# A change to a kernel

A Trainium2 kernel in raw Bass. Each change is traced through the code before it is run; then its result is given, and at the end why.

## The inputs

From the reference program:

~~~python
D_MODEL = 1024
BATCH = 1
SEQ = 512
DEPTH = 1
CHUNK = 64
D_MIX = D_MODEL
HGRN_WIDTH = D_MIX // 2
HGRN_EXPAND = 128
HGRN_HEADS = HGRN_WIDTH // HGRN_EXPAND
HGRN_DK = HGRN_EXPAND
HGRN_DV = HGRN_WIDTH // HGRN_HEADS
ATTN_WIDTH = D_MIX - HGRN_WIDTH
ATTN_HEAD_DIM = 64
ATTN_HEADS = ATTN_WIDTH // ATTN_HEAD_DIM
LEFT_CHUNKS = 8
BAND = (LEFT_CHUNKS + 1) * CHUNK
MAX_REL = 128
N_REL = 2 * MAX_REL + 1
N_GROUPS = 4
EXPERTS_PER_GROUP = 8
N_EXPERTS = N_GROUPS * EXPERTS_PER_GROUP
EXPERT_FF = D_MODEL // 4
TOP_K = 2
EPS = 1e-6
IN_SPLITS = [HGRN_WIDTH, 2 * HGRN_WIDTH, 3 * HGRN_WIDTH, 4 * HGRN_WIDTH,
             4 * HGRN_WIDTH + ATTN_WIDTH, 4 * HGRN_WIDTH + 2 * ATTN_WIDTH]
IN_COLS = 4 * HGRN_WIDTH + 3 * ATTN_WIDTH
kernel_name = "hymba_style_hgrn2_band_attn_hier_moe"
_drawn_inputs = setup_inputs
def setup_inputs(seed: int = 0) -> dict:
    key = jax.random.key(seed)
    ks = jax.random.split(key, 16)
    f32 = jnp.float32
    nrm = lambda k, shape, s: jax.random.normal(k, shape, f32) * s
    return {
        "x": nrm(ks[0], (BATCH, SEQ, D_MODEL), 1.0),
        "norm_mix_w": 1.0 + nrm(ks[1], (DEPTH, D_MODEL), 0.02),
        "w_in": nrm(ks[2], (DEPTH, D_MODEL, IN_COLS), D_MODEL ** -0.5),
        "hgrn_lower_bounds": nrm(ks[3], (DEPTH, HGRN_WIDTH), 0.5),
        "hgrn_gnorm_w": 1.0 + nrm(ks[4], (DEPTH, HGRN_WIDTH), 0.02),
        "attn_rel_bias": nrm(ks[5], (DEPTH, ATTN_HEADS, N_REL), 0.1),
        "attn_norm_w": 1.0 + nrm(ks[6], (DEPTH, ATTN_WIDTH), 0.02),
        "w_out": nrm(ks[7], (DEPTH, D_MIX, D_MODEL), D_MIX ** -0.5),
        "norm_ffn_w": 1.0 + nrm(ks[8], (DEPTH, D_MODEL), 0.02),
        "moe_w_group": nrm(ks[9], (DEPTH, D_MODEL, N_GROUPS), D_MODEL ** -0.5),
        "moe_w_expert": nrm(ks[10], (DEPTH, D_MODEL, N_EXPERTS), D_MODEL ** -0.5),
        "moe_w1": nrm(ks[11], (DEPTH, N_EXPERTS, D_MODEL, EXPERT_FF), D_MODEL ** -0.5),
        "moe_w3": nrm(ks[12], (DEPTH, N_EXPERTS, D_MODEL, EXPERT_FF), D_MODEL ** -0.5),
        "moe_w2": nrm(ks[13], (DEPTH, N_EXPERTS, EXPERT_FF, D_MODEL), EXPERT_FF ** -0.5),
        "final_norm_w": 1.0 + nrm(ks[14], (D_MODEL,), 0.02),
    }
def setup_inputs(seed=0):
    import zlib
    import numpy as np
    out = dict(_drawn_inputs(seed))
    spreads = {}
    factors = {'hgrn_gnorm_w': 9.393, 'final_norm_w': 8.257, 'attn_norm_w': 5.348, 'norm_ffn_w': 3.992}
    for name, (base, spread) in spreads.items():
        noise = np.random.default_rng([zlib.crc32(name.encode()), seed]).standard_normal(out[name].shape)
        drawn = base * np.exp(spread * noise) if base else spread * noise
        out[name] = __import__('jax').numpy.asarray(drawn.astype(out[name].dtype))
    for name, factor in factors.items():
        out[name] = (out[name] * factor).astype(out[name].dtype)
    return out
~~~

## The kernel

This version passes the check below. Parts that the changes do not touch are left out, as marked.

~~~python
from contextlib import ExitStack
import numpy as np
import concourse.bass as bass
from concourse import mybir
ALU = mybir.AluOpType
ACT = mybir.ActivationFunctionType
AX_X = mybir.AxisListType.X
F32 = mybir.dt.float32
I32 = mybir.dt.int32
U32 = mybir.dt.uint32
P = 128
T = 512
D = 1024
NT = T // P
KD = D // P
HW_ = 512
RH = 4
AH, AD = 8, 64
NREL = 257
# ... lines 20 to 32 stand in the diff
ARENA = 52800
GROUPS = ["f", "q", "v", "ak", "aq", "av", "g"]
GROUP_COL = {"q": 0, "f": 512, "v": 1024, "g": 1536, "aq": 2048, "ak": 2560, "av": 3072}
# ... lines 36 to 42 left out
        for half in range(2):
# ... lines 44 to 72 left out
        kind, i = step[0], step[1]
# ... lines 74 to 94 left out
def steps_after_recurrence():
# ... lines 96 to 107 left out
    for i in range(NT):
        at = 8 * i + 10
# ... lines 110 to 114 left out
        after = outs + 8
# ... lines 116 to 133 left out
def trunk(nc, x, w_in, w_out, rel_ext, vecs, w_route, norm_ffn, norm_final, w1, w3, w2, consts, out):
    ctx = ExitStack()
    with ctx:
        def sem(name):
            return ctx.enter_context(nc.semaphore(name))
        arena = ctx.enter_context(nc.sbuf_tensor("arena", [P, ARENA], F32))
        idx = ctx.enter_context(nc.sbuf_tensor("idx", [P, NCH], U32))
        pos_u = ctx.enter_context(nc.sbuf_tensor("pos_u", [P, NCH], U32))
        top_idx = ctx.enter_context(nc.sbuf_tensor("top_idx", [P, 16], U32))
        ctl = ctx.enter_context(nc.sbuf_tensor("ctl", [1, NE * (3 + MORE)], I32))
        PS = [ctx.enter_context(nc.psum_tensor(f"bank{b}", [P, 512], F32)) for b in range(8)]
        def part(at, size):
            return arena[:, at:at + size]
        xs = part(0, 4096).rearrange("p (i d) -> p i d", i=NT)
# ... lines 148 to 154 stand in the diff
        xn = [part(R + 2048, 1024), part(R + 3072, 1024)]
        kdT = part(R, 1536).rearrange("p (c n) -> p c n", c=3)
# ... lines 157 to 161 left out
        Q, K, S = 30720, 32768, 34816
# ... lines 163 to 166 left out
        Sasm = part(S, 2048).rearrange("p (b t) -> p b t", t=P)
        mixT = [part(K + 1024 * b, 1024).rearrange("p (k t) -> p k t", k=KD) for b in range(2)]
        h2T = [part(S + 1024 * b, 1024).rearrange("p (k t) -> p k t", k=KD) for b in range(2)]
        acc = part(36864, 512)
        V_, AQ, AK, AV = 37376, 39424, 41472, 43520
        vtok = part(V_, 2048).rearrange("p (c n) -> p c n", c=NT)
        h2tok = [part(V_, 1024), part(V_ + 1024, 1024)]
# ... lines 174 to 191 stand in the diff
        sm = 49664 + C_END + V_END + KD * 36 + 4
        small_at = [sm]
        def small(n):
            at = small_at[0]
            small_at[0] += n
            assert small_at[0] <= ARENA
            return part(at, n)
        ident, upper, ones_, iota = (cst[:, c:c + P] for c in (C_ID, C_UP, C_ONE, C_IOTA))
# ... lines 200 to 202 left out
        ebl = small(16)
        oss, ors = small(16), small(16)
        mx, rden = small(8), small(8)
        nmx, den, ams, ars = ([small(8) for b in range(2)] for n in range(4))
# ... lines 207 to 214 stand in the diff
        lg, gpad, gm8, goh, em, em8 = part(RW, 36), part(RW + 36, 8), part(RW + 44, 8), part(RW + 52, 4), part(RW + 56, 32), part(RW + 88, 8)
# ... lines 216 to 231 stand in the diff
        taken = [sem(f"bank_taken{b}") for b in range(8)]
        act_step, dve_step, pool_step = sem("act_step"), sem("dve_step"), sem("pool_step")
        x_sq, xn_done = sem("x_squares"), sem("xn_done")
        zprep_a, zprep_v = sem("gate_terms_act"), sem("gate_terms_dve")
        lv_sub, lv_exp, lv_mul = sem("level_diff"), sem("level_exp"), sem("level_operands")
        sasm_done = sem("scores_placed")
        o_sq, o_root, o_kept = sem("o_squares"), sem("o_root"), sem("o_kept")
        pr_max, pr_exp, pt_pe = sem("row_max"), sem("probs_exp"), sem("probs_transposed")
        at_ms, at_root, at_done = sem("att_squares"), sem("att_root"), sem("att_done")
# ... lines 241 to 252 stand in the diff
        def bank(name):
            return PS[PLAN[name][0]]
# ... lines 255 to 261 left out
        def wait_filled(eng, *name):
            b, n = PLAN[name]
            eng.wait_ge(filled[b], n + 1)
            return PS[b]
        def take(ins, *name):
            ins.then_inc(taken[PLAN[name][0]], 1)
        def wait_taken(eng, *name):
            b, n = PLAN[name]
            eng.wait_ge(taken[b], n + 1)
# ... lines 271 to 277 left out
        def expert_views(s):
            w = wslot[s]
            w13 = w[:, 0:2 * W13].rearrange("p (m k f) -> p m k f", m=2, k=KD)
# ... lines 281 to 286 stand in the diff
            chain(eng.tensor_scalar(u, in_, 1.0 / n, EPS, ALU.mult, ALU.add))
            chain(eng.tensor_scalar(y.bitcast(I32), u.bitcast(I32), -0.5, float(0x5F3759DF), ALU.mult, ALU.add))
            for step in range(3):
                chain(eng.tensor_tensor(w, y, y, ALU.mult))
# ... lines 291 to 298 left out
        def _(sp):
            def win(g, n):
                b = GROUP_BUF[g]
                sp.dma_start(ring[b], w_in_d[:, :, GROUP_COL[g]:GROUP_COL[g] + 512]).then_inc(win_in[b], 16)
            sp.dma_start(xs[:, 0, :], x_d[0]).then_inc(x_in[0], 16)
            sp.dma_start(cst, consts).then_inc(cst_in, 16)
            sp.dma_start(vec, vecs).then_inc(cst_in, 16)
            sp.dma_start(wr, w_route).then_inc(cst_in, 16)
            for i in range(1, NT):
                sp.dma_start(xs[:, i, :], x_d[i]).then_inc(x_in[i], 16)
            for n in range(4):
                win(GROUPS[n], n)
            wait_filled(sp, "f", 3)
            win("aq", 4)
            wait_filled(sp, "q", 3)
            win("av", 5)
            wait_filled(sp, "v", 3)
            win("g", 6)
            wait_filled(sp, "ak", 3)
            sp.dma_start(wout[0], w_out_d[:, :, 0:512]).then_inc(wout_in[0], 16)
            def expert(s, e, sem_):
                sp.dma_start(wslot[s][:, 0:W13], w1_d[e]).then_inc(sem_, 16)
                sp.dma_start(wslot[s][:, W13:2 * W13], w3_d[e]).then_inc(sem_, 16)
                sp.dma_start(expert_views(s)[1], w2_d[e]).then_inc(sem_, 16)
            wait_filled(sp, "aq", 3)
            bsrc = bass.AP(rel_ext.tensor, 0, [[1, P], [639, AH], [1, 512]])
            sp.dma_start(bias, bsrc).then_inc(bias_in, 16)
            wait_filled(sp, "o", 3)
            sp.dma_start(bc_ffn, norm_ffn.partition_broadcast(P)).then_inc(bc_in, 16)
            wait_filled(sp, "g", 3)
            sp.dma_start(wout[1], w_out_d[:, :, 512:1024]).then_inc(wout_in[1], 16)
            expert(0, 0, w_in_sem[0])
            def store_h2(i):
                sp.wait_ge(h2_done, i + 1)
                sp.dma_start(XN[i * P:(i + 1) * P, :], h2tok[i % 2]).then_inc(h2_out[i % 2], 16)
            store_h2(0)
            store_h2(1)
            sp.wait_ge(at_done, NT)
# ... lines 337 to 354 stand in the diff
            sp.wait_ge(out_sem, 16 * NT)
        @block.gpsimd
        def _(pool):
            pool.memset(acc, 1.0).then_inc(pool_step, 1)
            pool.wait_ge(pool_step, 1)
            pool.memset(acc.rearrange("p (c t) -> p c t", t=P)[:, :, 0:1], 0.0).then_inc(cleared, 1)
            pool.memset(Sasm, 0.0).then_inc(cleared, 1)
            steps = [1]
            def chain(ins):
                ins.then_inc(pool_step, 1)
                steps[0] += 1
                pool.wait_ge(pool_step, steps[0])
            for kind, i, *_ in STEPS:
# ... lines 368 to 373 left out
                if kind == "ffn_in":
                    pool.wait_ge(x2_sq, i + 1)
                    inverse_root(pool, chain, pool_scratch, 16, rstd2[:, i:i + 1], ssq2[:, i:i + 1], D).then_inc(x2_root, 1)
            pool.wait_ge(idx_done, 1)
            for b in range(2):
                pool.wait_ge(h2_out[b], 16 * NT // 2)
            pool.memset(xt[:, :, NA:SL], 0.0).then_inc(pads, 1)
            for c in range(NCH):
                if c >= 4:
# ... lines 383 to 395 stand in the diff
            for i in range(NT):
                pe.wait_ge(xn_done, i + 1)
# ... lines 398 to 422 left out
            def small_blocks(ps, lhs, rhs):
                for hc in range(16):
                    for j in range(4):
                        at = hc * P + 32 * j
# ... lines 427 to 434 left out
            def level(li):
                pe.wait_ge(lv_mul, li + 1)
                buf = L[li % 2]
                if li == 0:
                    for half in range(2):
                        ps = claim(pe, "level", 0, half)
                        for n in range(8):
                            at = (8 * half + n) * P
# ... lines 443 to 445 left out
                elif li == 1:
                    ps = claim(pe, "level", 1, 0)
                    for hc in range(16):
                        for j in range(2):
                            at = hc * P + 64 * j
# ... lines 451 to 481 left out
            def rec_out(c):
# ... lines 483 to 486 left out
                for h in range(RH):
                    last = pe.matmul(ps[:, h * P:(h + 1) * P], Sasm[:, 4 * h + c, :], vtok[:, c, h * P:(h + 1) * P],
                                     start=True, stop=c == 0)
                    if c:
                        at = (4 * h + c) * P
# ... lines 492 to 580 left out
            for c in range(NCH):
                pe.wait_ge(gat[c % 4], 16 * (c // 4 + 1))
                if c >= 2:
                    pe.wait_ge(xt_a, c - 1)
                    pe.wait_ge(xt_v, c - 1)
                for half in range(2):
                    for n in range(4):
# ... lines 588 to 657 stand in the diff
                return act.activation(out_, in_, f, **k)
            steps = [0]
            def chain(ins):
                ins.then_inc(act_step, 1)
                steps[0] += 1
                act.wait_ge(act_step, steps[0])
# ... lines 664 to 746 left out
            for step in STEPS:
# ... lines 748 to 764 left out
                if kind == "ffn_in":
                    wait_taken(act, "out", i, 0)
                    wait_taken(act, "out", i, 1)
                    if i >= 1:
                        act.wait_ge(x2_sq, i)
                    a(part(M + 1024 * i, 1024), xs[:, i, :], ACT.Square, accum_out=ssq2[:, i:i + 1]).then_inc(x2_sq, 1)
# ... lines 771 to 778 left out
                    act.wait_ge(r_exp_in, 2 * i + 2)
                    a(t4[:, 1:2], t4[:, 0:1], ACT.Exp).then_inc(r_exp, 1)
# ... lines 781 to 823 stand in the diff
                    act.wait_ge(f_sq, i)
                a(junk, xs[:, i, :], ACT.Square, accum_out=fssq[:, i:i + 1]).then_inc(f_sq, 1)
        @block.vector
        def _(v):
            steps = [0]
            def chain(ins):
                ins.then_inc(dve_step, 1)
                steps[0] += 1
                v.wait_ge(dve_step, steps[0])
# ... lines 833 to 835 left out
            for i in range(NT):
# ... lines 837 to 840 left out
                v.tensor_scalar(xn[i % 2], xs[:, i, :], rstd[:, i:i + 1], None, ALU.mult).then_inc(xn_done, 1)
# ... lines 842 to 847 left out
            v.tensor_tensor(lbw[:, 0:4], lb_in, lb_in, ALU.subtract).then_inc(zprep_v, 1)
# ... lines 849 to 851 left out
            v.tensor_tensor(lbw[:, 8:12], lbw[:, 8:12], lbw[:, 8:12], ALU.subtract).then_inc(zprep_v, 1)
# ... lines 853 to 858 left out
            v.scalar_tensor_tensor(L[1], L[0], 2.0, bcum, ALU.mult, ALU.add).then_inc(zprep_v, 1)
            v.wait_ge(zprep_a, 4)
            v.tensor_tensor(L[0], L[0], L[1], ALU.add).then_inc(zprep_v, 1)
            v.wait_ge(zprep_v, 4)
            v.tensor_tensor(L[1], bcum, L[0], ALU.add).then_inc(zprep_v, 1)
# ... lines 864 to 867 left out
            v.wait_ge(cleared, 1)
# ... lines 869 to 872 left out
            def diff(li):
# ... lines 874 to 878 left out
                v.tensor_tensor(l4[:, :, 1, :], b4[:, :, 1, :], mid, ALU.subtract).then_inc(lv_sub, 1)
            def operands(li):
# ... lines 881 to 884 left out
                v.tensor_tensor(l4[:, :, 1, :], l4[:, :, 1, :], q4[:, :, 1, :], ALU.mult).then_inc(lv_mul, 1)
            def masked(ps, m):
                w = cst[:, C_MASK + 32 * m:C_MASK + 32 * m + 32].unsqueeze(1).to_broadcast([P, 16, 32])
                return ps[:].rearrange("p (b t) -> p b t", t=32), w
            acc3 = acc.rearrange("p (b t) -> p b t", t=32)
            tmp3 = part(M, 512).rearrange("p (b t) -> p b t", t=32)
            def place(li):
                if li == 0:
                    for half in range(2):
                        ps = wait_filled(v, "level", 0, half)
                        take(v.tensor_copy(Sasm[0:64, 8 * half:8 * half + 8, 64:128],
                                           ps[0:64, :].rearrange("p (b t) -> p b t", t=64)), "level", 0, half)
                elif li == 1:
                    ps = wait_filled(v, "level", 1, 0)
                    v.tensor_copy(Sasm[0:32, :, 32:64], ps[0:32, :].rearrange("p (b t) -> p b t", t=32))
# ... lines 900 to 907 left out
            v.wait_ge(cleared, 2)
# ... lines 909 to 922 left out
            v.tensor_tensor(L[1], L[1], qT, ALU.mult).then_inc(lv_mul, 1)
            wait_filled(v, "level", 6, 0)
            last_b = bv[:, :, P - 1:P].to_broadcast([P, 16, P])
            v.tensor_tensor(L[0].rearrange("p (n t) -> p n t", t=P), last_b, bv, ALU.subtract).then_inc(lv_sub, 1)
# ... lines 927 to 931 left out
            v.tensor_tensor(L[0], L[0], kT, ALU.mult).then_inc(lv_mul, 1)
            v.wait_ge(lv_mul, 9)
            for c in range(3):
# ... lines 935 to 937 left out
                else:
                    for h in range(RH):
                        ins = v.scalar_tensor_tensor(states[:, c, h * P:(h + 1) * P], states[:, c - 1, h * P:(h + 1) * P],
# ... lines 941 to 943 left out
            for c in range(NT):
# ... lines 945 to 947 left out
                v.sem_inc(o_kept, 1)
# ... lines 949 to 952 left out
            for step in STEPS:
                kind, i = step[0], step[1]
                if kind == "score":
# ... lines 956 to 964 left out
                    v.tensor_scalar(nmx[i % 2][:, h:h + 1], mx[:, h:h + 1], -1.0, None, ALU.mult).then_inc(pr_max, 1)
                if kind == "att_norm":
# ... lines 967 to 974 left out
                    v.tensor_reduce(ams[i % 2], att_sq.rearrange("p (h d) -> p h d", h=AH), AX_X, ALU.add).then_inc(at_ms, 1)
                if kind == "att_scale":
                    v.wait_ge(at_root, i + 1)
                    o3 = mixed[:, i, 512:1024].rearrange("p (h d) -> p h d", h=AH)
                    v.tensor_tensor(o3, o3, ars[i % 2].unsqueeze(2).to_broadcast([P, AH, AD]), ALU.mult).then_inc(at_done, 1)
# ... lines 980 to 997 left out
                if kind == "h2":
# ... lines 999 to 1004 left out
                    turn = "p (d k) -> p k d"
                    v.scalar_tensor_tensor(h2tok[i % 2].rearrange("p (k d) -> p k d", k=KD), xs[:, i, :].rearrange(turn, k=KD),
                                           rstd2[:, i:i + 1], bc_ffn.rearrange(turn, k=KD), ALU.mult, ALU.mult).then_inc(h2_done, 1)
# ... lines 1008 to 1010 left out
                if kind == "route":
# ... lines 1012 to 1022 left out
                    v.tensor_scalar(gex, lg[:, 0:NG], gm8[:, 0:1], None, ALU.subtract).then_inc(r_exp_in, 1)
# ... lines 1024 to 1027 left out
                    v.tensor_tensor(t4[:, 0:1], em8[:, 1:2], em8[:, 0:1], ALU.subtract).then_inc(r_exp_in, 1)
# ... lines 1029 to 1032 left out
                    v.tensor_tensor(A[:, i, :], A12[:, 0:32], A12[:, 32:64], ALU.add).then_inc(assign_done, 1)
                    v.wait_ge(r_exp, 2 * i + 2)
                    chain(v.tensor_scalar(t4[:, 2:3], t4[:, 1:2], 1.0, None, ALU.add))
                    chain(v.tensor_tensor(t4[:, 2:3], t4[:, 2:3], gsum, ALU.mult))
                    chain(v.reciprocal(gate[:, i, 0:1], t4[:, 2:3]))
# ... lines 1038 to 1044 stand in the diff
                    chain(v.tensor_copy(cnt, ps[:, NT * NE:(NT + 1) * NE]))
# ... lines 1046 to 1053 stand in the diff
                    chain(v.tensor_tensor(over, pos.unsqueeze(2).to_broadcast([P, NCH, 8]),
                                          edges.unsqueeze(1).to_broadcast([P, NCH, 8]), ALU.is_ge))
                    chain(v.tensor_reduce(chunk, over, AX_X, ALU.add))
                    chain(v.scalar_tensor_tensor(within, chunk, -float(P), pos, ALU.mult, ALU.add))
                    chain(v.tensor_tensor(onehot_c, iota[:, 0:NCH].unsqueeze(1).to_broadcast([P, NCH, NCH]),
                                          chunk.unsqueeze(2).to_broadcast([P, NCH, NCH]), ALU.is_equal))
                    chain(v.tensor_tensor(onehot_c, onehot_c, cst[:, C_TOK:C_TOK + NCH].unsqueeze(2).to_broadcast([P, NCH, NCH]), ALU.mult))
                    v.tensor_tensor(onehot_p, iota.unsqueeze(1).to_broadcast([P, NCH, P]),
                                    within.unsqueeze(2).to_broadcast([P, NCH, P]), ALU.is_equal).then_inc(oh_done, 1)
# ... lines 1063 to 1129 stand in the diff
                    v.wait_ge(bc2_in, 16)
                chain(v.scalar_tensor_tensor(xs[:, i, :], yin[2 * i], gate[:, i, 0:1], xs[:, i, :], ALU.mult, ALU.add))
                v.scalar_tensor_tensor(xs[:, i, :], yin[2 * i + 1], gate[:, i, 1:2], xs[:, i, :], ALU.mult, ALU.add).then_inc(f_sum, 1)
                v.wait_ge(f_sq, i + 1)
                root(frstd[:, i:i + 1], fssq[:, i:i + 1], D)
                v.scalar_tensor_tensor(xs[:, i, :], xs[:, i, :], frstd[:, i:i + 1], bc_fin, ALU.mult, ALU.mult).then_inc(f_done, 1)
# ... lines 1136 to 1176 left out
~~~

## The check

Each version is built for the chip and then run in the instruction-level simulator with its race detector on. The run must end, and the outputs must be finite and agree with the reference within bounds. A version can fail by a data race, a semaphore race, a deadlock, NaN or inf, wrong values, a read of memory that it has not written, or a refusal by the build. The simulator fills memory that was never written with NaN and refuses most reads of bytes that still belong to an earlier tile.

## Change 1, to the kernel above

~~~diff
--- before.py
+++ after.py
@@ -20,13 +20,15 @@
 NG, NE, EPG, FF = 4, 32, 8, 256
 NA = 2 * T
 NCH = NA // P
-WIN = 96
+WIN = 64
 MORE = (T - 1) // WIN
+EXTRA = (NA - 1) // WIN
 SL = NA + WIN
 EPS = 1e-6
 NEG = -1e30
 HALVES = [64, 32, 16, 8, 4, 2, 1]
-WSLOTS = 4
+WSLOTS = 5
+PEEL, BODY = 2, 10
 W13, W2, WE = KD * FF, 2 * D, 2 * KD * FF + 2 * D
 C_ID, C_UP, C_ONE, C_IOTA, C_MASK, C_TOK, C_END = 0, 128, 256, 384, 512, 704, 712
 V_MIX, V_LB, V_OUT, V_END = 0, 8, 12, 20
@@ -148,7 +150,7 @@
         ring = [part(4096 + 4096 * b, 4096).rearrange("p (k n) -> p k n", k=KD) for b in range(4)]
         hT = part(20480, 4096).rearrange("p (k t) -> p k t", k=KD)
         wout = [ring[3], part(20480, 4096).rearrange("p (k n) -> p k n", k=KD)]
-        wslot = [part(24576, WE), part(4096 + WE, WE), part(4096, WE), part(4096 + 2 * WE, WE)]
+        wslot = [part(24576, WE), part(4096 + WE, WE), part(4096, WE), part(39424, WE), part(4096 + 2 * WE, WE)]
         R = 24576
         bcum = part(R, 2048)
         L = [part(R + 2048, 2048), part(R + 4096, 2048)]
@@ -174,18 +176,19 @@
         aqT = part(AQ, 2048).rearrange("p (b t) -> p b t", b=4)
         akT = part(AK, 2048).rearrange("p (b t) -> p b t", b=4)
         avt = part(AV, 2048).rearrange("p (c n) -> p c n", c=NT)
-        XT_, YT_ = 30720, 30720 + KD * SL
+        XT_ = 30720
         xt = part(XT_, KD * SL).rearrange("p (k t) -> p k t", k=KD)
-        yt = part(YT_, KD * SL).rearrange("p (k t) -> p k t", k=KD)
-        xg = [part(YT_ + 1024 * b, 1024) for b in range(4)]
-        SC = YT_ + 4096
-        onehot_p = part(SC, 1024).rearrange("p (a t) -> p a t", a=NCH)
         M = 45568
         mixed = part(M, 4096).rearrange("p (i n) -> p i n", i=NT)
-        bc_fin = part(YT_ + KD * SL, 1024)
-        yrow = [part(XT_ + 1024 * b, 1024) for b in range(4)]
+        xg = [part(M + 1024 * b, 1024) for b in range(4)]
+        SC = M + 1024
+        onehot_p = part(SC, 1024).rearrange("p (a t) -> p a t", a=NCH)
+        xwin = [part(M + 512 * b, 512).rearrange("p (k t) -> p k t", k=KD) for b in range(3)]
+        y_rows = [part(M + 512 * (3 + b), 512) for b in range(3)]
+        gu = [part(M + 512 * 6 + 256 * b, 256) for b in range(3)]
+        bc_fin = part(XT_ + 1024, 1024)
         yin = [part(4096 + 1024 * n, 1024) for n in range(2 * NT)]
-        junk = part(XT_ + 4096, 1024)
+        junk = part(XT_, 1024)
         cst = part(49664, C_END)
         vec = part(49664 + C_END, V_END)
         wr = part(49664 + C_END + V_END, KD * 36).rearrange("p (k n) -> p k n", k=KD)
@@ -207,8 +210,8 @@
         ssq2, rstd2 = small(NT), small(NT)
         gate = small(8).rearrange("p (i k) -> p i k", k=2)
         expid = small(8)
-        sil = [small(2 * WIN) for b in range(3)]
-        hid = [small(2 * WIN) for b in range(3)]
+        sil = [small(2 * WIN).rearrange("p (j t) -> p j t", j=2) for b in range(3)]
+        hid = [small(2 * WIN).rearrange("p (j t) -> p j t", j=2) for b in range(3)]
         fssq, frstd = small(NT), small(NT)
         root_scratch, pool_scratch = small(12), small(48)
         RW = 36864
@@ -216,16 +219,19 @@
         gex, gsum, t4 = part(RW + 96, 4), part(RW + 100, 1), part(RW + 104, 8)
         A12 = part(RW + 112, 64)
         A = part(RW + 176, 128).rearrange("p (i e) -> p i e", i=NT)
-        S0 = SC + 1024
-        hot = part(S0, 256).rearrange("p (i k e) -> p i k e", i=NT, k=2)
-        hotw = part(S0 + 256, 256).rearrange("p (i k e) -> p i k e", i=NT, k=2)
-        cnt, incl, off = part(S0 + 512, 32), part(S0 + 544, 32), part(S0 + 576, 32)
-        pos, chunk, within = part(S0 + 608, 8), part(S0 + 616, 8), part(S0 + 624, 8)
-        edges = part(S0 + 632, 8)
-        over = part(S0 + 640, 64).rearrange("p (a n) -> p a n", a=NCH)
-        onehot_c = part(S0 + 704, 64).rearrange("p (a n) -> p a n", a=NCH)
+        S0 = 22528
+        hot, hotw, hot1 = (part(S0 + 256 * n, 256).rearrange("p (i k e) -> p i k e", i=NT, k=2) for n in range(3))
+        cnt, incl, off = (part(S0 + 768 + 32 * n, 32) for n in range(3))
+        pos, chunk, within, edges, rank, row, late, wl = (part(S0 + 864 + 8 * n, 8) for n in range(8))
+        wl = wl[:, 0:MORE]
+        over = part(S0 + 928, 64).rearrange("p (a n) -> p a n", a=NCH)
+        onehot_c = part(S0 + 992, 64).rearrange("p (a n) -> p a n", a=NCH)
+        tbl = part(S0 + 1056, NE * (3 + MORE))
+        tw = part(S0 + 1056 + NE * (3 + MORE), NE * MORE).rearrange("p (e w) -> p e w", w=MORE)
+        rest = part(S0 + 1056 + NE * (3 + 2 * MORE), NE)
+        assert S0 + 1056 + NE * (4 + 2 * MORE) <= 24576
         XN = nc.dram_tensor("h2_rows", [T, D], F32, kind="Internal").ap()
-        Y = nc.dram_tensor("expert_rows", [NA, D], F32, kind="Internal").ap()
+        Y = nc.dram_tensor("expert_rows", [(NE + EXTRA + MORE) * WIN, D], F32, kind="Internal").ap()
         x_in, cst_in, win_in = [sem(f"x_in{i}") for i in range(NT)], sem("cst_in"), [sem(f"win_in{b}") for b in range(4)]
         wout_in, bias_in, bc_in = [sem("wout_in0"), sem("wout_in1")], sem("bias_in"), sem("bc_in")
         filled = [sem(f"bank_filled{b}") for b in range(8)]
@@ -241,12 +247,16 @@
         x2_sq, x2_root = sem("x2_squares"), sem("x2_root")
         h2_done, h2_out = sem("h2_done"), [sem("h2_stored0"), sem("h2_stored1")]
         r_exp_in, r_exp, assign_done = sem("router_exp_in"), sem("router_exp"), sem("assign_done")
+        rows_done = sem("output_rows_known")
         oh_done, idx_done, ctl_done = sem("onehots_done"), sem("idx_done"), sem("windows_done")
         w_in_sem = [sem(f"expert_weights_in{s}") for s in range(WSLOTS)]
         gat, xg_turned, xt_a, xt_v, pads = [sem(f"rows_gathered{b}") for b in range(4)], sem("rows_transposed"), sem("xt_copied_act"), sem("xt_copied_dve"), sem("pads_cleared")
-        m_h, m_sil, m_hid, m_y, m_yc_a, m_yc_v = sem("up_products"), sem("silu_done"), sem("hidden_done"), sem("down_products"), sem("y_copied_act"), sem("y_copied_dve")
-        e_h, e_sil, e_hid, e_y, e_yc_a, e_yc_v = sem("more_up_products"), sem("more_silu_done"), sem("more_hidden_done"), sem("more_down_products"), sem("more_y_copied_act"), sem("more_y_copied_dve")
-        y_turned, y_row_a, y_row_v, y_out = sem("y_transposed"), sem("y_rows_copied_act"), sem("y_rows_copied_dve"), [sem(f"y_rows_stored{b}") for b in range(4)]
+        m_w, m_h, m_gu, m_t, m_sil, m_hid, m_y, m_yc = (sem(n) for n in (
+            "window_copied", "up_products", "gate_up_copied", "gate_up_transposed", "silu_done", "hidden_done", "down_products", "y_copied"))
+        e_w, e_h, e_gu, e_t, e_sil, e_hid, e_y, e_yc, e_out = (sem(n) for n in (
+            "more_window_copied", "more_up_products", "more_gate_up_copied", "more_gate_up_transposed", "more_silu_done",
+            "more_hidden_done", "more_down_products", "more_y_copied", "more_y_stored"))
+        y_out = [sem(f"y_stored{b}") for b in range(2)]
         f_in = [sem(f"token_rows_in{i}") for i in range(NT)]
         f_sum, f_sq, f_done, out_sem = sem("final_sum"), sem("final_squares"), sem("final_rows"), sem("out_stored")
         bc2_in, cleared = sem("final_norm_in"), sem("cleared")
@@ -281,6 +291,20 @@
             return w13, w[:, 2 * W13:WE].rearrange("p (j n) -> p j n", j=2)
         def first_of(eng, e):
             return eng.value_load(ctl[0:1, bass.ds(e, 1)], min_val=0, max_val=NA)
+        def at(r, j, n=BODY):
+            return j if r is None else r * n + j
+        def all_experts(eng, one):
+            for j in range(PEEL):
+                one(None, j)
+            with eng.Fori(0, (NE - PEEL) // BODY) as r:
+                for j in range(PEEL, PEEL + BODY):
+                    one(r, j)
+        def further_windows(eng, e, window):
+            count = eng.value_load(ctl[0:1, bass.ds(e + NE, 1)], min_val=0, max_val=MORE)
+            with eng.If(count > 0):
+                before = eng.value_load(ctl[0:1, bass.ds(e + 2 * NE, 1)], min_val=0, max_val=EXTRA)
+                with eng.Fori(0, count) as w:
+                    window(before, w, e)
         def inverse_root(eng, chain, scratch, width, out_, in_, n):
             m = out_.shape[-1]
             u, y, w = (scratch[:, width * b:width * b + m] for b in range(3))
@@ -337,18 +361,30 @@
             expert(1, 1, w_in_sem[1])
             store_h2(2)
             expert(2, 2, w_in_sem[2])
+            expert(3, 3, w_in_sem[3])
             store_h2(3)
-            sp.wait_ge(x2_sq, NT)
+            wait_filled(sp, "out", 3, 1)
+            expert(4, 4, w_in_sem[4])
+            def store_y(r, j):
+                sp.wait_ge(m_yc, at(r, j + 1))
+                for half in range(2):
+                    sp.dma_start(Y[bass.ds(at(r, WIN * j, WIN * BODY), WIN), half * 512:(half + 1) * 512],
+                                 y_rows[j % 2][half * WIN:(half + 1) * WIN, :]).then_inc(y_out[j % 2], 16)
+            def reload(r, j):
+                sp.wait_ge(m_y, at(r, j + 1))
+                expert(j % WSLOTS, at(r, j + WSLOTS), w_in_sem[j % WSLOTS])
+            for j in range(PEEL):
+                reload(None, j)
+                store_y(None, j)
+            with sp.Fori(0, (NE - PEEL) // BODY - 1) as r:
+                for j in range(PEEL, PEEL + BODY):
+                    reload(r, j)
+                    store_y(r, j)
+            for j in range(NE - BODY, NE):
+                if j < NE - WSLOTS:
+                    reload(None, j)
+                store_y(None, j)
             sp.dma_start(bc_fin, norm_final.partition_broadcast(P)).then_inc(bc2_in, 16)
-            expert(3, 3, w_in_sem[3])
-            with sp.Fori(0, NE // WSLOTS - 1) as r:
-                for s in range(WSLOTS):
-                    sp.wait_ge(m_y, r * WSLOTS + s + 1)
-                    expert(s, r * WSLOTS + (WSLOTS + s), w_in_sem[s])
-            for c in range(NCH):
-                sp.wait_ge(y_row_a, c + 1)
-                sp.wait_ge(y_row_v, c + 1)
-                sp.dma_start(Y[c * P:(c + 1) * P, :], yrow[c % 4]).then_inc(y_out[c % 4], 16)
             for i in range(NT):
                 sp.wait_ge(f_done, i + 1)
                 sp.dma_start(out_d[i], xs[:, i, :]).then_inc(out_sem, 16)
@@ -383,13 +419,14 @@
                     pool.wait_ge(xg_turned, c - 3)
                 pool.indirect_dma_start(xg[c % 4], None, XN, bass.IndirectOffsetOnAxis(ap=idx[:, c:c + 1], axis=0),
                                         bounds_check=T - 1).then_inc(gat[c % 4], 16)
-            for b in range(4):
-                pool.wait_ge(y_out[b], 16 * NCH // 4)
+            pool.wait_ge(rows_done, 1)
+            for b in range(2):
+                pool.wait_ge(y_out[b], 16 * NE)
             for i in range(NT):
                 for k in range(2):
                     n = 2 * i + k
                     pool.indirect_dma_start(yin[n], None, Y, bass.IndirectOffsetOnAxis(ap=pos_u[:, n:n + 1], axis=0),
-                                            bounds_check=NA - 1).then_inc(f_in[i], 16)
+                                            bounds_check=(NE + EXTRA) * WIN - 1).then_inc(f_in[i], 16)
         @block.tensor
         def _(pe):
             pe.wait_ge(cst_in, 48)
@@ -588,70 +625,51 @@
                         k = 4 * half + n
                         last = pe.transpose(PS[4 * (c % 2) + half][:, n * P:(n + 1) * P], xg[c % 4][:, k * P:(k + 1) * P], ident)
                 last.then_inc(xg_turned, 1)
-            def up(ps, s, first, done):
+            def up(ps, s, xw, done):
                 w13, _ = expert_views(s)
-                for m in range(2):
-                    for j in range(2):
-                        for k in range(KD):
-                            at = (2 * m + j) * WIN
-                            last = pe.matmul(ps[:, at:at + WIN], w13[:, m, k, j * P:(j + 1) * P], xt[:, k, bass.ds(first, WIN)],
-                                             start=k == 0, stop=k == KD - 1)
+                for k in range(KD):
+                    for m in range(2):
+                        last = pe.matmul(ps[m * WIN:(m + 1) * WIN, 0:FF], xw[:, k, :], w13[:, m, k, :], start=k == 0, stop=k == KD - 1)
                 last.then_inc(done, 1)
-            def down(b0, h, s, done):
+            def turn(ps, g, done):
+                for j in range(2):
+                    last = pe.transpose(ps[:, j * P:(j + 1) * P], g[:, j * P:(j + 1) * P], ident)
+                last.then_inc(done, 1)
+            def down(ps, h, s, done):
                 _, w2v = expert_views(s)
-                for c in range(KD):
-                    for j in range(2):
-                        last = pe.matmul(PS[b0 + c // 4][:, (c % 4) * WIN:(c % 4 + 1) * WIN], w2v[:, j, c * P:(c + 1) * P],
-                                         h[:, j * WIN:(j + 1) * WIN], start=j == 0, stop=j == 1)
+                for j in range(2):
+                    for half in range(2):
+                        last = pe.matmul(ps[half * WIN:(half + 1) * WIN, :], h[:, j, :], w2v[:, j, half * 512:(half + 1) * 512],
+                                         start=j == 0, stop=j == 1)
                 last.then_inc(done, 1)
-            def more(e, s):
-                count = pe.value_load(ctl[0:1, bass.ds(e + NE, 1)], min_val=0, max_val=MORE)
-                with pe.If(count > 0):
-                    before = pe.value_load(ctl[0:1, bass.ds(e + 2 * NE, 1)], min_val=0, max_val=NCH + 3)
-                    with pe.Fori(0, count) as w:
-                        first = pe.value_load(ctl[0:1, bass.ds(e * MORE + w + 3 * NE, 1)], min_val=0, max_val=NA)
-                        up(PS[4], s, first, e_h)
-                        pe.wait_ge(e_hid, before + w + 1)
-                        down(5, hid[2], s, e_y)
-                        pe.wait_ge(e_yc_a, before + w + 1)
-                        pe.wait_ge(e_yc_v, before + w + 1)
-            pe.wait_ge(xt_a, NCH)
-            pe.wait_ge(xt_v, NCH)
-            pe.wait_ge(pads, 1)
+            def previous_down(r, j):
+                pe.wait_ge(m_hid, at(r, j))
+                if j >= 3:
+                    pe.wait_ge(m_yc, at(r, j - 2))
+                down(PS[4 + (j - 1) % 2], hid[(j - 1) % 2], (j - 1) % WSLOTS, m_y)
+            def one(r, j):
+                s = j % WSLOTS
+                pe.wait_ge(w_in_sem[s], at(r, 48 * (j // WSLOTS + 1), 48 * BODY // WSLOTS))
+                def window(before, w, e):
+                    pe.wait_ge(e_w, before + w + 1)
+                    up(PS[6], s, xwin[2], e_h)
+                    pe.wait_ge(e_gu, before + w + 1)
+                    turn(PS[7], gu[2], e_t)
+                    pe.wait_ge(e_hid, before + w + 1)
+                    down(PS[6], hid[2], s, e_y)
+                    pe.wait_ge(e_yc, before + w + 1)
+                further_windows(pe, at(r, j), window)
+                pe.wait_ge(m_w, at(r, j + 1))
+                if j >= 2:
+                    pe.wait_ge(m_gu, at(r, j - 1))
+                up(PS[j % 2], s, xwin[j % 2], m_h)
+                if j >= 1:
+                    previous_down(r, j)
+                pe.wait_ge(m_gu, at(r, j + 1))
+                turn(PS[2 + j % 2], gu[j % 2], m_t)
             pe.wait_ge(ctl_done, 1)
-            for e in range(WSLOTS):
-                pe.wait_ge(w_in_sem[e], 48)
-                more(e, e)
-                up(PS[e % 2], e, first_of(pe, e), m_h)
-                if e >= 1:
-                    pe.wait_ge(m_hid, e)
-                    if e >= 2:
-                        pe.wait_ge(m_yc_a, e - 1)
-                        pe.wait_ge(m_yc_v, e - 1)
-                    down(2, hid[(e - 1) % 2], e - 1, m_y)
-            with pe.Fori(1, NE // WSLOTS) as r:
-                for s in range(WSLOTS):
-                    pe.wait_ge(w_in_sem[s], r * 48 + 48)
-                    more(r * WSLOTS + s, s)
-                    up(PS[s % 2], s, first_of(pe, r * WSLOTS + s), m_h)
-                    pe.wait_ge(m_hid, r * WSLOTS + s)
-                    pe.wait_ge(m_yc_a, r * WSLOTS + (s - 1))
-                    pe.wait_ge(m_yc_v, r * WSLOTS + (s - 1))
-                    down(2, hid[(s - 1) % 2], (s - 1) % WSLOTS, m_y)
-            pe.wait_ge(m_hid, NE)
-            pe.wait_ge(m_yc_a, NE - 1)
-            pe.wait_ge(m_yc_v, NE - 1)
-            down(2, hid[1], WSLOTS - 1, m_y)
-            pe.wait_ge(m_yc_a, NE)
-            pe.wait_ge(m_yc_v, NE)
-            for c in range(NCH):
-                if c >= 2:
-                    pe.wait_ge(y_row_a, c - 1)
-                    pe.wait_ge(y_row_v, c - 1)
-                for half in range(2):
-                    for n in range(4):
-                        last = pe.transpose(PS[4 * (c % 2) + half][:, n * P:(n + 1) * P], yt[:, 4 * half + n, c * P:(c + 1) * P], ident)
-                last.then_inc(y_turned, 1)
+            all_experts(pe, one)
+            previous_down(None, NE)
         @block.scalar
         def _(act):
             def a(out_, in_, f, **k):
@@ -781,43 +799,40 @@
             for c in range(NCH):
                 act.wait_ge(xg_turned, c + 1)
                 a(xt[:, 4:8, c * P:(c + 1) * P], PS[4 * (c % 2) + 1][:].rearrange("p (k t) -> p k t", k=4), ACT.Copy).then_inc(xt_a, 1)
-            def y_copy(b0, first, done):
-                a(yt[:, 0:4, bass.ds(first, WIN)], PS[b0][:, 0:4 * WIN].rearrange("p (k t) -> p k t", k=4), ACT.Copy).then_inc(done, 1)
-            def more(e):
-                count = act.value_load(ctl[0:1, bass.ds(e + NE, 1)], min_val=0, max_val=MORE)
-                with act.If(count > 0):
-                    before = act.value_load(ctl[0:1, bass.ds(e + 2 * NE, 1)], min_val=0, max_val=NCH + 3)
-                    with act.Fori(0, count) as w:
-                        act.wait_ge(e_h, before + w + 1)
-                        a(sil[2], PS[4][:, 0:2 * WIN], ACT.Silu).then_inc(e_sil, 1)
-                        first = act.value_load(ctl[0:1, bass.ds(e * MORE + w + 3 * NE, 1)], min_val=0, max_val=NA)
-                        act.wait_ge(e_y, before + w + 1)
-                        y_copy(5, first, e_yc_a)
+            def keep_y(r, j):
+                act.wait_ge(m_y, at(r, j + 1))
+                if j >= 2:
+                    act.wait_ge(y_out[j % 2], at(r, 32 * (j // 2), 16 * BODY))
+                a(y_rows[j % 2], PS[4 + j % 2][:], ACT.Copy).then_inc(m_yc, 1)
+            def one(r, j):
+                def window(before, w, e):
+                    act.wait_ge(e_h, before + w + 1)
+                    a(gu[2], PS[6][:, 0:FF], ACT.Copy).then_inc(e_gu, 1)
+                    act.wait_ge(e_t, before + w + 1)
+                    a(sil[2], PS[7][:, 0:2 * P].rearrange("p (j m t) -> p j m t", j=2, m=2)[:, :, 0, :], ACT.Silu).then_inc(e_sil, 1)
+                    act.wait_ge(e_y, before + w + 1)
+                    a(y_rows[2], PS[6][:], ACT.Copy).then_inc(e_yc, 1)
+                    act.wait_ge(e_yc, before + w + 1)
+                    row = (before + w) * WIN + NE * WIN
+                    for half in range(2):
+                        act.dma_start(Y[bass.ds(row, WIN), half * 512:(half + 1) * 512],
+                                      y_rows[2][half * WIN:(half + 1) * WIN, :]).then_inc(e_out, 16)
+                    act.wait_ge(e_out, (before + w) * 32 + 32)
+                further_windows(act, at(r, j), window)
+                act.wait_ge(m_h, at(r, j + 1))
+                if j >= 2:
+                    act.wait_ge(m_t, at(r, j - 1))
+                a(gu[j % 2], PS[j % 2][:, 0:FF], ACT.Copy).then_inc(m_gu, 1)
+                if j >= 1:
+                    keep_y(r, j - 1)
+                act.wait_ge(m_t, at(r, j + 1))
+                if j >= 2:
+                    act.wait_ge(m_hid, at(r, j - 1))
+                a(sil[j % 2], PS[2 + j % 2][:, 0:2 * P].rearrange("p (j m t) -> p j m t", j=2, m=2)[:, :, 0, :],
+                  ACT.Silu).then_inc(m_sil, 1)
             act.wait_ge(ctl_done, 1)
-            for e in range(WSLOTS):
-                more(e)
-                act.wait_ge(m_h, e + 1)
-                a(sil[e % 2], PS[e % 2][:, 0:2 * WIN], ACT.Silu).then_inc(m_sil, 1)
-                if e >= 1:
-                    first = first_of(act, e - 1)
-                    act.wait_ge(m_y, e)
-                    y_copy(2, first, m_yc_a)
-            with act.Fori(1, NE // WSLOTS) as r:
-                for s in range(WSLOTS):
-                    more(r * WSLOTS + s)
-                    act.wait_ge(m_h, r * WSLOTS + s + 1)
-                    a(sil[s % 2], PS[s % 2][:, 0:2 * WIN], ACT.Silu).then_inc(m_sil, 1)
-                    first = first_of(act, r * WSLOTS + (s - 1))
-                    act.wait_ge(m_y, r * WSLOTS + s)
-                    y_copy(2, first, m_yc_a)
-            first = first_of(act, NE - 1)
-            act.wait_ge(m_y, NE)
-            y_copy(2, first, m_yc_a)
-            for c in range(NCH):
-                act.wait_ge(y_turned, c + 1)
-                if c >= 4:
-                    act.wait_ge(y_out[c % 4], 16)
-                a(yrow[c % 4][:, 512:1024], PS[4 * (c % 2) + 1][:], ACT.Copy).then_inc(y_row_a, 1)
+            all_experts(act, one)
+            keep_y(None, NE - 1)
             for i in range(NT):
                 act.wait_ge(f_sum, i + 1)
                 if i:
@@ -1038,7 +1053,7 @@
                     chain(v.tensor_tensor(gate[:, i, 1:2], gate[:, i, 0:1], t4[:, 1:2], ALU.mult))
                 if kind == "sort":
                     i8 = iota[:, 0:NE].unsqueeze(1).unsqueeze(1).to_broadcast([P, NT, 2, NE])
-                    chain(v.tensor_tensor(hot, i8, expid.rearrange("p (i k) -> p i k", k=2).unsqueeze(3).to_broadcast([P, NT, 2, NE]),
+                    chain(v.tensor_tensor(hot1, i8, expid.rearrange("p (i k) -> p i k", k=2).unsqueeze(3).to_broadcast([P, NT, 2, NE]),
                                           ALU.is_equal))
                     chain(v.tensor_scalar(edges, iota[:, 1:9], float(P), None, ALU.mult))
                     ps = wait_filled(v, "rank")
@@ -1046,8 +1061,8 @@
                     chain(v.tensor_tensor_scan(incl, ones_[:, 0:NE], cnt, 0.0, ALU.mult, ALU.add))
                     chain(v.tensor_tensor(off, incl, cnt, ALU.subtract))
                     rank4 = ps[:, 0:NT * NE].rearrange("p (i e) -> p i e", i=NT).unsqueeze(2).to_broadcast([P, NT, 2, NE])
-                    take(v.tensor_tensor(hotw, hot, rank4, ALU.mult), "rank")
-                    chain(v.tensor_tensor(hot, hot, off.unsqueeze(1).unsqueeze(1).to_broadcast([P, NT, 2, NE]), ALU.mult))
+                    take(v.tensor_tensor(hotw, hot1, rank4, ALU.mult), "rank")
+                    chain(v.tensor_tensor(hot, hot1, off.unsqueeze(1).unsqueeze(1).to_broadcast([P, NT, 2, NE]), ALU.mult))
                     wait_taken(v, "rank")
                     chain(v.tensor_tensor(hotw, hotw, hot, ALU.add))
                     chain(v.tensor_reduce(pos, hotw.rearrange("p i k e -> p (i k) e"), AX_X, ALU.add))
@@ -1063,67 +1078,61 @@
                     ps = wait_filled(v, "list")
                     take(v.tensor_copy(idx[:], ps[:, 0:NCH]), "list")
                     wait_taken(v, "list")
-                    v.tensor_copy(pos_u[:], pos).then_inc(idx_done, 1)
-                    n1, o1 = cnt[0:1], off[0:1]
-                    W0 = SC
-                    tbl = part(W0, NE * (3 + MORE))[0:1]
-                    tw = part(W0 + NE * (3 + MORE), NE * MORE)[0:1].rearrange("p (e w) -> p e w", w=MORE)
-                    wl = part(W0 + NE * (3 + 2 * MORE), MORE)[0:1]
-                    rest = part(W0 + NE * (3 + 2 * MORE) + 8, NE)[0:1]
-                    chain(v.tensor_copy(tbl[:, 0:NE], o1))
-                    chain(v.tensor_scalar(wl, iota[0:1, 1:1 + MORE], float(WIN), None, ALU.mult))
-                    wlb = wl.unsqueeze(1).to_broadcast([1, NE, MORE])
-                    chain(v.tensor_tensor(tw, n1.unsqueeze(2).to_broadcast([1, NE, MORE]), wlb, ALU.is_gt))
+                    v.sem_inc(idx_done, 1)
+                    chain(v.tensor_copy(tbl[:, 0:NE], off))
+                    chain(v.tensor_scalar(wl, iota[:, 1:1 + MORE], float(WIN), None, ALU.mult))
+                    wlb = wl.unsqueeze(1).to_broadcast([P, NE, MORE])
+                    chain(v.tensor_tensor(tw, cnt.unsqueeze(2).to_broadcast([P, NE, MORE]), wlb, ALU.is_gt))
                     chain(v.tensor_reduce(tbl[:, NE:2 * NE], tw, AX_X, ALU.add))
-                    chain(v.tensor_tensor_scan(rest, ones_[0:1, 0:NE], tbl[:, NE:2 * NE], 0.0, ALU.mult, ALU.add))
+                    chain(v.tensor_tensor_scan(rest, ones_[:, 0:NE], tbl[:, NE:2 * NE], 0.0, ALU.mult, ALU.add))
                     chain(v.tensor_tensor(tbl[:, 2 * NE:3 * NE], rest, tbl[:, NE:2 * NE], ALU.subtract))
-                    chain(v.tensor_scalar(rest, n1, -float(WIN), None, ALU.add))
-                    st = tbl[:, 3 * NE:].rearrange("p (e w) -> p e w", w=MORE)
-                    chain(v.tensor_tensor(tw, rest.unsqueeze(2).to_broadcast([1, NE, MORE]), wlb, ALU.min))
-                    chain(v.tensor_tensor(st, tw, o1.unsqueeze(2).to_broadcast([1, NE, MORE]), ALU.add))
-                    v.tensor_copy(ctl[:], tbl).then_inc(ctl_done, 1)
+                    chain(v.tensor_tensor(tbl[:, 3 * NE:].rearrange("p (e w) -> p e w", w=MORE), wlb,
+                                          off.unsqueeze(2).to_broadcast([P, NE, MORE]), ALU.add))
+                    v.tensor_copy(ctl[:], tbl[0:1]).then_inc(ctl_done, 1)
+                    chain(v.tensor_tensor(hotw, hot1, off.unsqueeze(1).unsqueeze(1).to_broadcast([P, NT, 2, NE]), ALU.mult))
+                    chain(v.tensor_reduce(rank, hotw.rearrange("p i k e -> p (i k) e"), AX_X, ALU.add))
+                    chain(v.tensor_tensor(rank, pos, rank, ALU.subtract))
+                    chain(v.tensor_tensor(hotw, hot1, tbl[:, 2 * NE:3 * NE].unsqueeze(1).unsqueeze(1).to_broadcast([P, NT, 2, NE]), ALU.mult))
+                    chain(v.tensor_reduce(row, hotw.rearrange("p i k e -> p (i k) e"), AX_X, ALU.add))
+                    chain(v.tensor_scalar(row, row, float(NE - 1), None, ALU.add))
+                    chain(v.tensor_tensor(row, row, expid, ALU.subtract))
+                    chain(v.tensor_scalar(late, rank, float(WIN), None, ALU.is_ge))
+                    chain(v.tensor_tensor(row, row, late, ALU.mult))
+                    chain(v.tensor_tensor(row, row, expid, ALU.add))
+                    chain(v.scalar_tensor_tensor(row, row, float(WIN), rank, ALU.mult, ALU.add))
+                    v.tensor_copy(pos_u[:], row).then_inc(rows_done, 1)
             for c in range(NCH):
                 v.wait_ge(xg_turned, c + 1)
                 v.tensor_copy(xt[:, 0:4, c * P:(c + 1) * P], PS[4 * (c % 2)][:].rearrange("p (k t) -> p k t", k=4)).then_inc(xt_v, 1)
             def hidden(ps, b, done):
-                v.tensor_tensor(hid[b], sil[b], ps[:, 2 * WIN:4 * WIN], ALU.mult).then_inc(done, 1)
-            def y_copy(b0, first, done):
-                v.tensor_copy(yt[:, 4:8, bass.ds(first, WIN)], PS[b0 + 1][:, 0:4 * WIN].rearrange("p (k t) -> p k t", k=4)).then_inc(done, 1)
-            def more(e):
-                count = v.value_load(ctl[0:1, bass.ds(e + NE, 1)], min_val=0, max_val=MORE)
-                with v.If(count > 0):
-                    before = v.value_load(ctl[0:1, bass.ds(e + 2 * NE, 1)], min_val=0, max_val=NCH + 3)
-                    with v.Fori(0, count) as w:
-                        v.wait_ge(e_sil, before + w + 1)
-                        hidden(PS[4], 2, e_hid)
-                        first = v.value_load(ctl[0:1, bass.ds(e * MORE + w + 3 * NE, 1)], min_val=0, max_val=NA)
-                        v.wait_ge(e_y, before + w + 1)
-                        y_copy(5, first, e_yc_v)
+                v.tensor_tensor(hid[b], sil[b], ps[:, 0:2 * P].rearrange("p (j m t) -> p j m t", j=2, m=2)[:, :, 1, :],
+                                ALU.mult).then_inc(done, 1)
+            def copy_window(b, first, done):
+                v.tensor_copy(xwin[b], xt[:, :, bass.ds(first, WIN)]).then_inc(done, 1)
+            def previous_hidden(r, j):
+                v.wait_ge(m_sil, at(r, j))
+                if j >= 3:
+                    v.wait_ge(m_y, at(r, j - 2))
+                hidden(PS[2 + (j - 1) % 2], (j - 1) % 2, m_hid)
+            def one(r, j):
+                def window(before, w, e):
+                    copy_window(2, v.value_load(ctl[0:1, bass.ds(e * MORE + w + 3 * NE, 1)], min_val=0, max_val=NA), e_w)
+                    v.wait_ge(e_sil, before + w + 1)
+                    hidden(PS[7], 2, e_hid)
+                further_windows(v, at(r, j), window)
+                first = first_of(v, at(r, j))
+                if j >= 2:
+                    v.wait_ge(m_h, at(r, j - 1))
+                copy_window(j % 2, first, m_w)
+                if j >= 1:
+                    previous_hidden(r, j)
+            for c in range(NCH):
+                v.wait_ge(xt_v, c + 1)
+            v.wait_ge(xt_a, NCH)
+            v.wait_ge(pads, 1)
             v.wait_ge(ctl_done, 1)
-            for e in range(WSLOTS):
-                more(e)
-                v.wait_ge(m_sil, e + 1)
-                hidden(PS[e % 2], e % 2, m_hid)
-                if e >= 1:
-                    first = first_of(v, e - 1)
-                    v.wait_ge(m_y, e)
-                    y_copy(2, first, m_yc_v)
-            with v.Fori(1, NE // WSLOTS) as r:
-                for s in range(WSLOTS):
-                    more(r * WSLOTS + s)
-                    v.wait_ge(m_sil, r * WSLOTS + s + 1)
-                    hidden(PS[s % 2], s % 2, m_hid)
-                    first = first_of(v, r * WSLOTS + (s - 1))
-                    v.wait_ge(m_y, r * WSLOTS + s)
-                    y_copy(2, first, m_yc_v)
-            first = first_of(v, NE - 1)
-            v.wait_ge(m_y, NE)
-            y_copy(2, first, m_yc_v)
-            for c in range(NCH):
-                v.wait_ge(y_turned, c + 1)
-                if c >= 4:
-                    v.wait_ge(y_out[c % 4], 16)
-                v.tensor_copy(yrow[c % 4][:, 0:512], PS[4 * (c % 2)][:]).then_inc(y_row_v, 1)
+            all_experts(v, one)
+            previous_hidden(None, NE)
             for i in range(NT):
                 v.wait_ge(f_in[i], 32)
                 if i == 0:
~~~

### Trace

1. Hunks, in order.
   - Constants: WIN 64, MORE 511//64=7, EXTRA 15, SL 1088, WSLOTS 5, PEEL 2, BODY 10.
   - `wslot` gains 39424.
   - `yt` and `yrow` go. `xg` and `onehot_p` move to M=45568, where `xwin`, `y_rows` and `gu` are added. `bc_fin` and `junk` move into xt.
   - `sil`/`hid` become [P,2,64]. Sort scratch moves to S0=22528. Y grows to 54*64 rows.
   - New semaphores m_w, m_gu, m_t, m_yc, e_w, e_gu, e_t, e_yc, e_out and rows_done; y_out goes from four to two.
   - Helpers `at`, `all_experts`, `further_windows`.
   - SP: reload and store_y. Pool: waits and bounds.
   - PE: up, turn, down. ACT: gu copy, Silu, keep_y, extra-window stores.
   - DVE: row numbers, window copy, hidden.

2. Arena layout. WE = 6144. The slots are 24576..30720, 10240..16384, 4096..10240, 39424..45568 and 16384..22528. xt is 30720..39424, so it ends where slot 3 begins. S0 scratch ends at 22528+1056+32*18 = 24160, below 24576. In M: xwin 45568..47104, y_rows ..48640, gu ..49408, below 49664. The small areas shrink, since `sil`/`hid` take 768 words instead of 1152.

3. Are slots 3 and 4 loaded over live data? Slot 3 covers exactly AQ, AK and AV, and its load follows `sp.wait_ge(at_done, NT)`, after attention. Slot 4 covers wout[0] and half of wout[1]. `wait_filled(sp, "out", 3, 1)` precedes it, and matmuls complete in program order. DVE writes `hot1` after routing tile 3, which came from those outputs. The homes of bias and bc_ffn are in lines left out.

4. `onehot_p` (46592..47616) lies in xg[1]. The gathers wait for `idx_done`, which DVE raises after the "list" bank has been filled and copied, so PE has finished with onehot_p. The xwin, gu and y_rows writes follow xg_turned for all eight chunks: DVE waits `xt_v` to 8, `xt_a` NCH and `pads`, and m_w follows from those.

5. `up`: lhsT xw[:,k,:] is [128,64], rhs is [128,256], and the output is partitions 0..63 or 64..127 of one bank. Two groups are open at once with interleaved starts. Does the second start clear the first's bits? The Trainium skill's PSUM page says a zero region is the bank times the quadrants written, and groups in different quadrants are independent. Hence both sums stand. `down` does the same with half 0 and 1 at 512 columns, one full bank.

6. `turn` gives ps[:, j*128 + m*64 + t]. Silu takes m=0 (w1) and `hidden` multiplies by m=1 (w3). It has one PSUM and one SBUF input, which is legal. y_rows holds (half, t) by 512, and the two stores put it in Y columns half*512 in natural order.

7. Rows. Expert e stores at 64e. Further windows store at 2048+(before+w)*64; the largest that ranges permit is 15+6=21, ending at (32+22)*64 = 54*64, which is Y's size. The row formula is (e)*64+rank if rank<64. Otherwise it is (31+before)*64+rank, and rank 64 gives (32+before)*64. That is right. A window starting at 1024 reads xt up to 1088, the zero pad.

8. Weight semaphores. PE waits 48*(j//5+1)+96r: expert 0 needs 48, expert 12 (r=1, j=2) needs 48+96=144 on slot 2, its third load, and expert 31 (r=2, j=11) needs 144+192=336 on slot 1, the seventh load. SP's loop runs r=0,1 with experts 2..21 and reloads up to 26. The tail 22..26 reloads 27..31. Counts agree.

9. Deadlock check at middle expert j. DVE copies window j, then does hidden(j-1), needing sil(j-1) from ACT's previous turn. PE does up(j), then down(j-1). ACT does gu(j), then keep_y(j-1), then waits for turn(j), which PE does after m_gu. SP reloads on m_y and stores on m_yc. No cycle appears. Further windows run before each engine's main part, in one order on all three.

10. Now the guards inside the body, where the static j starts at 2 for every r. `previous_down(r, j)` has `if j >= 3: pe.wait_ge(m_yc, ...)`. At r=1, j=2 it computes down(11) into PS[5] with no wait for the copy of expert 9. Is that ordered otherwise? PE waited m_gu >= 12 in one(11), and ACT issued keep_y(9) in one(10), ahead of the gu copy for 11. ACT's queue is strict FIFO, so the copy precedes. This order rests on the chain, not on the guard.

11. `previous_hidden` at r=1, j=2 skips m_y and overwrites hid[1]. It waited m_sil >= 12. ACT's Silu for 11 followed keep_y(10), which waited m_y >= 11, so down(9) had finished. Ordered.

12. `keep_y(r, j - 1)` at r=1, j=2 has inner j=1. Its lines are `act.wait_ge(m_y, at(r, j + 1))`, here 12, and `if j >= 2: act.wait_ge(y_out[j % 2], ...)`, skipped since 1 < 2. The write goes to y_rows[1] for expert 11. Who last read y_rows[1]? SP's two DMAs for expert 9, which bring y_out[1] to 5*32=160.

13. Does another wait show those DMAs finished? ACT's waits on y_out[1] are: expert 9, 32*4=128; expert 11, none; expert 13 (r=1, inner j=3), 32+160=192. The 160 threshold is never waited on. For expert 10 ACT waits on y_out[0] >= 160, the even experts only. SP issues store_y(9), then reload(10) and store_y(10), gated on m_y and m_yc, without waiting for y_out. Its next weight load after store 9 is expert 15's, not consumed before keep_y(11).

14. Even SP's issue of store 9 is not shown to precede the write. m_y and m_yc run from PE and ACT to SP, and nothing before expert 11 comes back except y_out[0] >= 160, which covers store 8, earlier than store 9. So ACT's write of y_rows[1] and the DMA read of expert 9 are unordered. It repeats at r=2 with expert 21 against 19 (320 unwaited). The peel cannot show it, because expert 1 is the first user of that buffer.

15. Remaining: bc_fin in xt is loaded after store_y(31) has waited m_yc 32, behind every window copy. Pool waits 16*32=512 on each y_out, 16 experts times 32. Extra windows each wait e_out before ACT moves on, so the final gather sees them. PS[6], PS[7] and y_rows[2] reuse is closed by e_gu, e_hid, e_yc and e_out.

16. Weighing: layouts, counts and arithmetic hold. The fault met first is the missing y_out wait at the first keep_y of loop trips 1 and 2. A DMA may in practice finish in time, so the values could be right, but the missing order is present on every schedule and a race detector should report ACT's write against the DMA's read of y_rows[1]. The forecast is a data race.

Verdict before the run: it fails with a data race (chance of passing: 12 in 100).

### Result

The version failed with a data race.

~~~text
RaceCondition: Single-core race (core 0)
WRITE(arena) without proper synchronization with prior op READ(arena) that updates y_stored1 to 144, but this WRITE only waited on y_stored1 >= 128. The prior op is SDMA packets on HWDGE queue of SP (qSPDynamicHW) engines 0,1,2,3,4,5,6,7,8,9,10,11,12,13,14,15 (#85 on engine 0).
Prior Instruction I-311 :  SP DMACopy out=[dt.float32@expert_rows_set:R[SP_tmp_309][[1024, 64], [1, 512]], R64[SP_bcreg1_lo:SP_bcreg1_hi]] in=[dt.float32@arena_set+47616:[[52800, 64], [1, 512]], R64[SP_bcreg1_lo:SP_bcreg1_hi]] queue=qSPDynamicHW mode=Copy oob_is_err=True cce_op=AluOpType.bypass single_packet=False ant_dge_precooked=False  update:S[y_stored1]+=16
Current Instruction I-4016 : ACT Activation wait:S[down_products]>=R[Activation_tmp_4013] out=[dt.float32@arena_set+47616:[[52800, 128], [1, 512]]] in=[dt.float32@bank5_set:[[512, 128], [1, 512]], 0, 1, 0] func=ActivationFunctionType.Copy  update:S[y_copied]++1
~~~

## Trying a fix

Steps 12 to 14 found it. Offset 47616 is `y_rows[1]`. I-311 reads it for expert 9 and lifts `y_stored1` to 144; I-4016, expert 11's copy, had waited only for 128. Inside the loop inner j = 1 also needs `keep_y`'s wait, whose formula already gives 160r.

~~~diff
--- before.py
+++ after.py
@@ -802,5 +802,5 @@
             def keep_y(r, j):
                 act.wait_ge(m_y, at(r, j + 1))
-                if j >= 2:
+                if j >= 2 or r is not None:
                     act.wait_ge(y_out[j % 2], at(r, 32 * (j // 2), 16 * BODY))
                 a(y_rows[j % 2], PS[4 + j % 2][:], ACT.Copy).then_inc(m_yc, 1)
~~~

Inner j = 1 now waits for 0, 160 and 320 on trips 0, 1 and 2: no store, stores 1 to 9, stores 1 to 19. Each counted store depends only on earlier copies, so no deadlock. The guards in `previous_down` and `previous_hidden` skip likewise, but steps 10 and 11 order them, and expert 11 passed both before the message. The remaining risk is the final gather and closing rows, which the stopped run never reached. Chance of passing: 88 in 100.

The patched version passed the check.

The run confirms that the added wait keeps the check quiet through the last expert and the final rows; it was not run on a chip. The patch cures the fault. It gives up no part of the change, and its wait for 0 on trip 0 holds nothing back. The stopped run had also not reached the output copies of experts 12 to 31.

## Why change 1 failed

The deciding rule is in the message and on the Trainium skill's DMA page: only the full completion count shows that a DMA is done. Before the change the rows were copied in plain Python loops over c, where `if c >= 4:` tested the real chunk and `act.wait_ge(y_out[c % 4], 16)` stood at each reuse of a `yrow` buffer. In the new loop body the guard tests the unrolled index, which equals the expert only on the first trip. Nothing else orders this read before the write, so a chip could store expert 11's values in expert 9's rows. Not run there.

The trace in hindsight. The forecast of a data race was right. Steps 12 and 13 decided it.

Step 14 is false in "nothing before expert 11 comes back except y_out[0] >= 160". PE also waits `w_in_sem[2]` for 144 before down(11). That is expert 12's load, issued by reload(7), before store 9, so the finding stands.

Step 1 is false in that `junk` moves into xt: it lay there before, at `XT_ + 4096`, and moves within it. Nothing in the finding rests on that.

The failing run settles only the expert 9 and 11 pair. Expert 21 against 19 follows from the code, since that run stopped earlier. The patched version waits in both places, for 160 and 320, and passed.

It left the guards of steps 10 and 11 as they were, so its pass bears out that other waits, with ACT's own order, cover them. Step 3 left bias and bc_ffn to left-out lines.

To carry over. When a loop is peeled and its body unrolled with static indices, evaluate every `if j >= n` guard at the body's first index, including calls with j-1, for the second trip: either the peel is long enough that no needed buffer-reuse wait is dropped there, or the guard must also hold whenever the code is inside the loop.
